# A change to a kernel

A Trainium2 kernel in raw Bass. Each change is traced through the code before it is run; then its result is given, and at the end why.

## The inputs

From the reference program:

~~~python
D_MODEL = 1024
BATCH = 1
SEQ = 256
DEPTH = 2
HEAD_DIM = 64
N_HEADS_A = 8
WIDTH_A = N_HEADS_A * HEAD_DIM
DILATION_PATTERNS = ((128, 1), (512, 4), (2048, 16))
ROPE_DIM = HEAD_DIM // 4
ROPE_THETA = 500000.0
N_HEADS_B = 8
WIDTH_B = N_HEADS_B * HEAD_DIM
DECAY_LORA = 64
ICLR_LORA = 64
GATE_LORA = 128
RWKV_LN_EPS = 64e-5
WIDTH_C = 512
CONV_WIDTH = 3
N_HEADS_D = 4
HEAD_DIM_D = 128
WIDTH_D = N_HEADS_D * HEAD_DIM_D
DN_CHUNK = 64
D_FF_DENSE = 2816
N_EXPERTS = 8
TOP_K = 2
D_FF_EXPERT = 3584
EVEN_IN = 3 * WIDTH_A + 3 * WIDTH_B
ODD_SPLITS = (WIDTH_C, 2 * WIDTH_C, 3 * WIDTH_C, 3 * WIDTH_C + 3 * WIDTH_D, 3 * WIDTH_C + 4 * WIDTH_D, 3 * WIDTH_C + 4 * WIDTH_D + 2 * N_HEADS_D)
ODD_IN = ODD_SPLITS[-1] + 2 * N_HEADS_D
NORM_EPS = 1e-6
NEG_INF = -1e30
kernel_name = "hybrid_dilated_rwkv7_conv_deltanet_moe"
~~~

The reference program's inputs, by name, type and shape:

~~~text
x: float32 [1, 256, 1024]
positions: int32 [1, 256]
ev_mix_norm: float32 [1, 1024]
ev_w_in: float32 [1, 1024, 3072]
ev_q_norm: float32 [1, 64]
ev_k_norm: float32 [1, 64]
ev_shift_mu: float32 [1, 2, 1536]
ev_lora_mu: float32 [1, 2, 1024]
ev_w0: float32 [1, 2, 512]
ev_w1: float32 [1, 2, 1024, 64]
ev_w2: float32 [1, 2, 64, 512]
ev_a0: float32 [1, 2, 512]
ev_a1: float32 [1, 2, 1024, 64]
ev_a2: float32 [1, 2, 64, 512]
ev_g1: float32 [1, 1024, 128]
ev_g2: float32 [1, 128, 512]
ev_k_k: float32 [1, 512]
ev_k_a: float32 [1, 512]
ev_r_k: float32 [1, 8, 64]
ev_ln_w: float32 [1, 512]
ev_ln_b: float32 [1, 512]
ev_w_out: float32 [1, 1024, 1024]
ev_ffn_norm: float32 [1, 1024]
ev_ffn_gate: float32 [1, 1024, 2816]
ev_ffn_up: float32 [1, 1024, 2816]
ev_ffn_down: float32 [1, 2816, 1024]
od_mix_norm: float32 [1, 1024]
od_w_in: float32 [1, 1024, 3600]
od_conv_c: float32 [1, 3, 512]
od_conv_dn: float32 [1, 3, 1536]
od_A_log: float32 [1, 2, 4]
od_dt_bias: float32 [1, 2, 4]
od_dn_norm: float32 [1, 128]
od_w_out: float32 [1, 1024, 1024]
od_ffn_norm: float32 [1, 1024]
od_router: float32 [1, 1024, 8]
od_moe_gate: float32 [1, 8, 1024, 3584]
od_moe_up: float32 [1, 8, 1024, 3584]
od_moe_down: float32 [1, 8, 3584, 1024]
~~~

## The kernel

This version passes the check below. Parts that the changes do not touch are left out, as marked.

~~~python
import numpy as np
import concourse.bass as bass
from concourse import mybir
from contextlib import ExitStack
F32 = mybir.dt.float32
F32R = mybir.dt.float32r
I32 = mybir.dt.int32
ACT = mybir.ActivationFunctionType
ALU = mybir.AluOpType
AX = mybir.AxisListType
ADD, SUB, MUL, MAX, MIN = ALU.add, ALU.subtract, ALU.mult, ALU.max, ALU.min
P = 128
D = 1024
SEQ = 256
TT = SEQ // P
KT = D // P
HA, DH = 8, 64
# ... lines 18 to 22 left out
NE = 8
ROPE_HALF = 8
# ... lines 25 to 27 left out
NEG = -1e30
UPTO = 4
SLOT = 4096
NSTAT = 3
HALF = 2048
NHALF = 7
NSTAGE = 3
EC = 512
# ... lines 36 to 43 left out
ACT_STEPS = {n: i + 1 for i, n in enumerate(
    "sin_rdy qk_std kk_std ln_std ba_sb sp_l ge_rdy on_std rt_exp".split())}
DVE_STEPS = {n: i + 1 for i, n in enumerate(
# ... lines 47 to 73 left out
def hybrid_trunk(nc, A, out):
    COL, NCOL = layout()
# ... lines 76 to 78 left out
    before, count, where = [None] * NSTAT, [0] * NSTAT, {}
# ... lines 80 to 83 left out
        before[s] = (kind, n)
# ... lines 85 to 91 left out
    with ctx:
# ... lines 93 to 99 left out
        x_sb = sb("x_sb", [P, TT, D])
        xn = sb("xn", [P, TT, D])
        arena = sb("arena", [P, 11272])
        eps_col = sb("eps_col", [P, 2])
        wsmall = sb("wsmall", [P, KT * 24])
        ba_w = wsmall[:, 0:KT * 16].rearrange("p (k n) -> p k n", k=KT)
        router_w = wsmall[:, KT * 16:KT * 24].rearrange("p (k n) -> p k n", k=KT)
        flag = sb("flag", [P, 1], I32)
        vecrows = sb("vecrows", [P, 2, P])
        cols = sb("cols", [P, NCOL])
        cmix = sb("cmix", [P, 24])
        ident = sb("ident", [P, P])
        ones = sb("ones", [P, P])
        bones = sb("bones", [P, P])
        head_ind = sb("head_ind", [P, 4, HA])
        tri = sb("tri", [P, 4, P])
# ... lines 116 to 129 left out
        with nc.sbuf_tensor("scr", [P, NSTAGE * 2 * HALF + KT * SEQ], F32) as scr:
# ... lines 131 to 138 left out
        hT = scr[:, NSTAGE * 2 * HALF:NSTAGE * 2 * HALF + KT * SEQ].rearrange("p (k s) -> p k s", k=KT)
        B = [ctx.enter_context(nc.psum_tensor(f"bank{i}", [P, 512], F32)) for i in range(8)]
# ... lines 141 to 154 left out
        ssq, sbias, std, rstd = sm.take(TT, 2), sm.take(TT), sm.take(TT), sm.take(TT)
        cosT, sinT = sm.take(TT, ROPE_HALF), sm.take(TT, ROPE_HALF)
        ang, red, freq = sm.take(TT, ROPE_HALF), sm.take(TT, ROPE_HALF), sm.take(ROPE_HALF)
# ... lines 158 to 162 left out
        cmid, emid, eend, sscale = sm.take(HA), sm.take(HA), sm.take(HA), sm.take(HA)
# ... lines 164 to 230 left out
        yTo, ktok, vto, osum = g_o4.take(KT, SEQ), g_o4.take(TT, 512), g_o4.take(TT, 512), g_o4.take(TT, 512)
# ... lines 232 to 245 left out
        prob, oh1, oh2, esc = sm.take(TT, NE), sm.take(TT, NE), sm.take(TT, NE), sm.take(TT, NE)
        gates_ext, rank_ext = sm.take(TT, NE + 1), sm.take(TT, NE + 1)
        gates, rank = gates_ext[:, :, 0:NE], rank_ext[:, :, 0:NE]
        asg, ew = sm.take(TT, NE), sm.take(NE)
        m1, m2, esum = sm.take(TT), sm.take(TT), sm.take(TT)
        cntf = sm.take(1)
# ... lines 252 to 259 left out
        stored = sem("stored")
        sp_pace = sem("sp_pace")
        act_step = sem("act_step")
        dve_step = sem("dve_step")
        dve_chain = sem("dve_chain")
# ... lines 265 to 270 left out
        std_rdy = sem("std_rdy")
        xn_rdy = sem("xn_rdy")
        xnT_ps = sem("xnT_ps")
        hT_act = sem("hT_act")
        hT_dve = sem("hT_dve")
        x_rdy = sem("x_rdy")
# ... lines 277 to 327 left out
        o_ps = sem("o_ps")
# ... lines 329 to 350 left out
        rt_ps, rank_ps, flag_rdy = (sem(n) for n in (
# ... lines 352 to 355 left out
        ey_sb, cmb_ps, cmb_sb = (sem(n) for n in ("ey_sb", "cmb_ps", "cmb_sb"))
# ... lines 357 to 398 left out
        def _(sp):
            def load(kind, n):
                s, prev, _ = where[kind, n]
                if prev:
                    sp.wait_ge(*used_up(*prev))
# ... lines 404 to 430 left out
                for dst, src in parts:
                    sp.dma_start(dst, src).then_inc(landed[s], 16)
            for a in range(TT):
                sp.dma_start(x_sb[:, a, :], A["x"][0, P * a:P * a + P, :]).then_inc(x_in[a], 16)
            sp.dma_start(vecrows[0:N0, 0, :], A["vecs"][0:N0, :]).then_inc(vec_in, 16)
            sp.dma_start(vecrows[0:N1, 1, :], A["vecs"][N0:N0 + N1, :]).then_inc(vec_in, 16)
# ... lines 437 to 440 left out
            sp.dma_start(rows[:, :], A["rows"].to_broadcast([P, A["rows"].shape[1]])).then_inc(rows_in, 16)
            sp.dma_start(wsmall[:, :], A["wsmall"]).then_inc(wsmall_in, 16)
            for kind, n, _ in chunks[2:]:
                load(kind, n)
            if UPTO >= 4:
                wg, wu, wd = (A[n][0] for n in ("od_moe_gate", "od_moe_up", "od_moe_down"))
                def expert_load(e, r):
                    kind, j, h = order[r]
                    v = ring[:, (r % NHALF) * HALF:(r % NHALF + 1) * HALF]
                    if kind == "down":
                        f0 = EC * j + EC // 2 * h
                        src = wd[e, f0:f0 + EC // 2, :].rearrange("o (k p) n -> p (o k) n", p=P)
                        v = v.rearrange("p (k n) -> p k n", k=EC // P // 2)
                    else:
                        src = (wg if kind == "gate" else wu)[e, D // 2 * h:D // 2 * h + D // 2,
                                                             EC * j:EC * j + EC].rearrange("o (k p) n -> p (o k) n", p=P)
                        v = v.rearrange("p (k n) -> p k n", k=KT // 2)
                    sp.dma_start(v, src).then_inc(landed_e[r % NHALF], 16)
                def expert_pass(ps):
                    for r in range(NHALF):
                        if ps:
                            sp.wait_ge(w_lo, NE * PER * ps - NHALF + r + 1)
                        elif r < 2 * NSTAT:
                            sp.wait_ge(*used_up(*before[r // 2]))
                        expert_load(slice(0, 1), r)
                    with sp.Fori(0, NE - 1) as i:
                        for r in range(NHALF, PER + NHALF):
                            sp.wait_ge(w_lo, i * PER + (NE * PER * ps + r - NHALF + 1))
                            if order[r % PER][1:] == (0, 0):
                                sp.sem_inc(sp_pace, 1)
                            expert_load(bass.ds(i + 1 if r >= PER else i, 1), r % PER)
# ... lines 472 to 484 stand in the diff
            def link(ins):
                chain[0] += 1
                ins.then_inc(pool_chain, 1)
                pool.wait_ge(pool_chain, chain[0])
            link(pool.memset(ident[:, :], 0.0))
            link(pool.affine_select(out=ident[:, :], in_=ident[:, :], compare_op=ALU.not_equal, fill=1.0, base=0,
                                    pattern=[[-1, P]], channel_multiplier=1))
            pool.sem_inc(ident_rdy, 1)
            link(pool.memset(ones[:, :], 1.0))
            link(pool.affine_select(out=bmask[:, :], in_=ones[:, 0:P // BLK], compare_op=ALU.is_ge, fill=0.0, base=0,
# ... lines 495 to 503 left out
            pool.affine_select(out=tri[:, 0, :], in_=ones[:, :], compare_op=ALU.is_gt, fill=0.0, base=0,
                               pattern=[[-1, P]], channel_multiplier=1)
            pool.affine_select(out=tri[:, 1, :], in_=ones[:, :], compare_op=ALU.is_gt, fill=0.0, base=0,
                               pattern=[[1, P]], channel_multiplier=-1)
            pool.affine_select(out=tri[:, 2, :], in_=ones[:, :], compare_op=ALU.is_ge, fill=0.0, base=0,
                               pattern=[[1, P]], channel_multiplier=-1)
            pool.affine_select(out=tri[:, 3, :], in_=ones[:, :], compare_op=ALU.is_ge, fill=0.0, base=0,
# ... lines 511 to 525 left out
            def level_masks(p, mats, blocks):
                Am = INVB[p][3]
                for lev in range(LEV0, NLEV):
                    for g in range(2):
                        if lev > LEV0:
                            pool.wait_ge(x_ps, inv_seq(p, lev - 1, g))
                        elif p % 4 == 0:
                            pool.wait_ge(dve_step, DVE_STEPS[blocks])
# ... lines 534 to 544 left out
        def _(act):
            chain = [0]
            def link(ins):
                chain[0] += 1
                ins.then_inc(act_chain, 1)
                act.wait_ge(act_chain, chain[0])
            def norm(ni, name):
                act.activation(sbias[:, 0:1], eps_col[:, 0:1], ACT.Sqrt)
                if ni == 0:
                    for a in range(TT):
                        act.wait_ge(x_in[a], 16)
                        link(act.activation(xn[:, a, :], x_sb[:, a, :], ACT.Square, accum_out=ssq[:, a, 0:1]))
                        act.activation(std[:, a:a + 1], ssq[:, a, 0:1], ACT.Sqrt, scale=1.0 / D,
                                       bias=eps_col[:, 0:1]).then_inc(std_rdy, 1)
                else:
                    for n in range(2):
                        for a in range(TT):
                            act.wait_ge(x_rdy, 4 * (ni - 1) + 2 * n + a + 1)
                            c = slice(512 * n, 512 * n + 512)
                            link(act.activation(xn[:, a, c], x_sb[:, a, c], ACT.Square, accum_out=ssq[:, a, n:n + 1]))
                            if n == 0:
                                act.activation(sbias[:, a:a + 1], ssq[:, a, 0:1], ACT.Identity, scale=1.0 / D,
                                               bias=eps_col[:, 0:1])
                            else:
                                act.activation(std[:, a:a + 1], ssq[:, a, 1:2], ACT.Sqrt, scale=1.0 / D,
                                               bias=sbias[:, a:a + 1]).then_inc(std_rdy, 1)
                if ni == 0:
                    act.wait_ge(cols_rdy, 1)
                if ni == 1:
                    for k in range(KT):
                        act.wait_ge(xnT_ps, 4 * ni + k // 2 + 1)
                        last = act.activation(x_h[:, k, :], B[k // 2][:, SEQ * (k % 2):SEQ * (k % 2) + SEQ], ACT.Copy,
                                              scale=cols[:, COL[name] + k:COL[name] + k + 1])
                        if k % 2:
                            last.then_inc(xh_rdy if k < KT - 1 else hT_act, 1)
                    return
                for k in range(KT // 2):
                    act.wait_ge(xnT_ps, 4 * ni + k // 2 + 1)
                    last = act.activation(hT[:, k, :], B[k // 2][:, SEQ * (k % 2):SEQ * (k % 2) + SEQ], ACT.Copy,
                                          scale=cols[:, COL[name] + k:COL[name] + k + 1])
                last.then_inc(hT_act, 1)
            act.wait_ge(eps_rdy, 1)
            norm(0, "ev_mix_norm")
            for i in range(6):
                act.wait_ge(qkv_ps, i + 1)
                act.activation(qkv[:, i % 2, 512 * (i // 2):512 * (i // 2) + 512], B[i][:, :],
                               ACT.Copy).then_inc(qkv_sb, 1)
            act.wait_ge(dve_step, DVE_STEPS["red_rdy"])
            act.activation(sinT, red, ACT.Sin)
            act.activation(cosT, ang, ACT.Sin).then_inc(act_step, 1)
            act.wait_ge(dve_step, DVE_STEPS["qk_sum"])
            act.activation(hsr, hs, ACT.Sqrt, scale=1.0 / DH, bias=eps_col[:, 0:1]).then_inc(act_step, 1)
# ... lines 597 to 604 left out
            for i in range(2):
                if i:
                    act.wait_ge(dve_step, DVE_STEPS["mix_rdy"])
                for z in range(2):
                    for j in range(4):
# ... lines 610 to 612 left out
                        src = B[3 + (m // 2) % 3][:, SEQ * (m % 2):SEQ * (m % 2) + SEQ]
                        act.activation((sw, ic)[i][:, z, j, :], src, ACT.Sigmoid,
                                       bias=cols[:, b:b + 1]).then_inc(wa_sb, 1)
# ... lines 616 to 665 left out
            for n, (p, odd) in enumerate(A_BANK):
                act.wait_ge(a_ps, n + 1)
                act.activation(Apair[:, p, odd], B[n][:, :].rearrange("p (u s) -> p u s", u=4),
                               ACT.Copy, scale=-1.0).then_inc(a_sb, 1)
# ... lines 670 to 672 left out
            for p in range(4):
                inv_copies(p)
                for g in range(2):
                    act.wait_ge(r_ps, 2 * p + g + 1)
                    act.activation(Rm[g], B[4 + g][:, 0:256].rearrange("p (u v) -> p u v", u=4), ACT.Copy,
                                   scale=-1.0).then_inc(r_sb, 1)
                for g in range(2):
                    act.wait_ge(u_ps, 2 * p + g + 1)
                    act.activation(Um[g], B[6 + g][:, 0:256].rearrange("p (u v) -> p u v", u=4),
                                   ACT.Copy).then_inc(u_sb, 1)
# ... lines 683 to 686 left out
            act.wait_ge(dve_step, DVE_STEPS["ln_sum"])
            act.activation(hsr[:, :, 0:8], hs[:, :, 0:8], ACT.Sqrt, scale=1.0 / DH,
                           bias=eps_col[:, 1:2]).then_inc(act_step, 1)
            for i in range(4):
                act.wait_ge(yT_ps, i + 1)
                act.activation(yT[:, 2 * i:2 * i + 2, :], B[i][:, :].rearrange("p (j s) -> p j s", j=2),
                               ACT.Copy).then_inc(yT_sb, 1)
            if UPTO >= 2:
                def piece_hi(q):
# ... lines 696 to 699 left out
                    act.activation(homes[q % NHOME], ring[:, v], ACT.Copy).then_inc(pc_hi, 1)
# ... lines 701 to 703 left out
                for q in range(NHOME, len(pieces) + NHOME):
# ... lines 705 to 709 left out
                    for n in piece_duties[q]:
# ... lines 711 to 713 left out
                        act.activation(hf_h[:, 2 * (n % 4):2 * (n % 4) + 2, :].rearrange("p f s -> p (f s)"),
                                       hf[:, n % 2, :], ACT.Copy).then_inc(hf_hi, 1)
            if UPTO >= 3:
# ... lines 717 to 720 left out
                act.activation(alpha, ba[:, :, 8:16], ACT.Copy).then_inc(act_step, 1)
                act.wait_ge(dve_step, DVE_STEPS["sp_y"])
                link(act.activation(gs, gs, ACT.Exp, scale=-1.0))
                act.activation(ea, alog_row, ACT.Exp)
                act.activation(gs, gs, ACT.Ln, bias=1.0).then_inc(act_step, 1)
                def od_copies(m0, m1):
                    for m in range(m0, m1):
                        act.wait_ge(cv_ps, m + 1)
                        dst = cbx[:, 2 * m:2 * m + 2, :] if m < 6 else qkvr[:, 2 * m - 12:2 * m - 10, :]
                        act.activation(dst, B[m % 4][:, :].rearrange("p (t s) -> p t s", t=2),
                                       ACT.Copy).then_inc(cv_sb, 1)
# ... lines 732 to 735 left out
                def od_length(i):
                    for n in range(2):
                        act.wait_ge(l2_ps, 2 * i + n + 1)
                        act.activation(xn[:, i, 512 * n:512 * n + 512], B[(6, 0)[i] + n][:, :], ACT.Sqrt,
                                       bias=eps_col[:, 0:1]).then_inc(l2_std, 1)
                od_copies(0, 5)
                act.wait_ge(dve_step, DVE_STEPS["gc_rdy"])
                act.activation(ge, gt, ACT.Exp).then_inc(act_step, 1)
# ... lines 744 to 754 left out
                for c in range(TT):
                    act.wait_ge(kk2_ps, c + 1)
                    act.activation(kkm[c], B[c][:, :].rearrange("p (u s) -> p u s", u=4), ACT.Copy)
                    act.activation(kqm[c], B[2 + c][:, :].rearrange("p (u s) -> p u s", u=4),
                                   ACT.Copy).then_inc(kk2_sb, 1)
                for i in range(4):
                    act.wait_ge(tk_ps, i + 1)
                    act.activation((ktok, vto)[i // 2][:, i % 2, :], B[4 + i][:, :], ACT.Copy).then_inc(tk_sb, 1)
                for p in range(4, 6):
                    for g in range(2):
                        i = 2 * (p - 4) + g
                        act.wait_ge(dd_rdy, i + 1)
                        last = act.activation(attn[p - 4][g], attn[p - 4][g], ACT.Exp)
                        if g == 0:
                            last = act.activation(Do[p - 4], Do[p - 4], ACT.Exp, scale=-1.0)
                        last.then_inc(dd_exp, 1)
                for g in range(2):
                    act.activation(qe[g], B[6 + g][:, :].rearrange("p (u s) -> p u s", u=4), ACT.Exp)
                    act.activation(ke[g], B[6 + g][:, :].rearrange("p (u s) -> p u s", u=4),
                                   ACT.Exp).then_inc(qe_exp, 1)
                for p in range(4, 6):
                    inv_copies(p)
                    for g in range(2):
                        act.wait_ge(ou_ps, 2 * (p - 4) + g + 1)
                        act.activation(Uo[g], B[6 + g][:, :].rearrange("p (u s) -> p u s", u=4),
                                       ACT.Copy).then_inc(ou_sb, 1)
                act.wait_ge(dve_step, DVE_STEPS["on_sum"])
                act.activation(hsr[:, :, 0:4], hs[:, :, 0:4], ACT.Sqrt, scale=1.0 / DHD,
# ... lines 783 to 796 stand in the diff
                    for n in range(2):
                        act.activation(ysb[:, 512 * n:512 * n + 512], B[4 + n][:, :], ACT.Copy).then_inc(ey_sb, 1)
                def expert(ps, i, at):
                    first = at == 0
                    def duty(what, j):
                        if what == "tokens":
                            for r in range(2):
                                act.wait_ge(xg_sb, i * 2 + 2 * (at + NE * ps) + r + 1)
                                act.activation(xgs[:, 0, 4 * r:4 * r + 4, :], xg[:, 4 * r:4 * r + 4, :],
                                               ACT.Copy).then_inc(x_hi, 1)
# ... lines 807 to 809 left out
                        elif what == "gates":
                            act.wait_ge(st_ps, i + (at + NE * ps + 1))
                            act.activation(selgT, B[3][:, 0:TT * P], ACT.Copy).then_inc(st_sb, 1)
# ... lines 813 to 815 left out
                        elif what == "turned":
                            act.wait_ge(ht_ps, i * NC_E + (NC_E * (at + NE * ps) + 1 + j))
                            act.activation(ehs[:, j % 2, 0], B[6 + j % 2][:, :].rearrange("p (k s) -> p k s", k=4),
                                           ACT.Copy).then_inc(ht_hi, 1)
                    for r in range(PER + 1):
                        for what, j in duties[r]:
                            duty(what, j)
                        if r < PER:
# ... lines 824 to 826 left out
                            act.activation(wst[:, r % NSTAGE, 0, :], ring[:, (r % NHALF) * HALF:(r % NHALF + 1) * HALF],
                                           ACT.Copy).then_inc(w_hi, 1)
# ... lines 829 to 834 left out
                act.wait_ge(flag_rdy, 1)
# ... lines 836 to 838 left out
        def _(dve):
            chain = [0]
            def link(ins):
                chain[0] += 1
                ins.then_inc(dve_chain, 1)
                dve.wait_ge(dve_chain, chain[0])
            def norm(ni, name):
                for a in range(TT):
                    dve.wait_ge(std_rdy, TT * ni + a + 1)
                    link(dve.reciprocal(rstd[:, a:a + 1], std[:, a:a + 1]))
                    dve.tensor_scalar(xn[:, a, :], x_sb[:, a, :], rstd[:, a:a + 1], None, MUL).then_inc(xn_rdy, 1)
                if ni == 1:
                    for k in range(KT):
                        if k < KT - 2:
                            dve.wait_ge(xh_rdy, k // 2 + 1)
                        else:
                            dve.wait_ge(hT_act, ni + 1)
                        dve.scalar_tensor_tensor(x_l[:, k, :], B[k // 2][:, SEQ * (k % 2):SEQ * (k % 2) + SEQ],
                                                 cols[:, COL[name] + k:COL[name] + k + 1], x_h[:, k, :].bitcast(F32),
                                                 MUL, SUB).then_inc(xl_rdy if k < KT - 1 else hT_dve, 1)
                    return
                for k in range(KT // 2, KT):
                    dve.wait_ge(xnT_ps, 4 * ni + k // 2 + 1)
                    last = dve.tensor_scalar(hT[:, k, :], B[k // 2][:, SEQ * (k % 2):SEQ * (k % 2) + SEQ],
                                             cols[:, COL[name] + k:COL[name] + k + 1], None, MUL)
                last.then_inc(hT_dve, 1)
                dve.wait_ge(hT_dve, ni + 1)
                dve.wait_ge(hT_act, ni + 1)
            dve.memset(eps_col[:, 0:1], NORM_EPS)
            dve.memset(eps_col[:, 1:2], LN_EPS).then_inc(eps_rdy, 1)
# ... lines 869 to 873 left out
            dve.tensor_copy(cols[:, N0:NCOL], B[7][:, P:P + N1]).then_inc(cols_rdy, 1)
# ... lines 875 to 899 left out
            dve.tensor_tensor(amask, amask, mw1, ADD).then_inc(mask_rdy, 1)
# ... lines 901 to 1149 left out
            def residual(layer):
                for n in range(2):
                    for a in range(TT):
                        dve.wait_ge(o_ps, 4 * layer + 2 * n + a + 1)
                        v = x_sb[:, a, 512 * n:512 * n + 512]
                        dve.tensor_tensor(v, B[4 + 2 * n + a][:, :], v, ADD).then_inc(x_rdy, 1)
                dve.wait_ge(x_rdy, 4 * layer + 4)
# ... lines 1157 to 1180 left out
            if UPTO >= 3:
# ... lines 1182 to 1209 left out
                def od_conv(k0, k1):
# ... lines 1211 to 1214 left out
                    if k1 % 4 == 0:
                        dve.tensor_copy(cntf, gt[:, 0, 0:1]).then_inc(conv_rdy, 1)
                def od_square(i):
                    dve.wait_ge(silu_rdy, i + 1)
                    v = qkvc[:, 4 * i:4 * i + 4, :].rearrange(flat)
                    dve.tensor_tensor(xn[:, i, :], v, v, MUL).then_inc(l2_sq, 1)
# ... lines 1221 to 1267 left out
                dve.wait_ge(dve_step, DVE_STEPS["blk2_rdy"])
# ... lines 1269 to 1278 left out
                for p in range(4, 6):
# ... lines 1280 to 1297 left out
                    for g in range(2):
                        z, c = INV[p][g]
                        if p == 4:
                            dve.wait_ge(ou_sb, g + 1)
                            dve.wait_ge(act_step, ACT_STEPS["ge_rdy"])
                            dve.tensor_tensor(Ug[g], Uo[g], ge[:, c, 4 * z:4 * z + 4].unsqueeze(2).to_broadcast(
# ... lines 1304 to 1306 left out
                    for g in range(2):
# ... lines 1308 to 1311 left out
                        else:
                            dve.tensor_tensor(osum[:, c, :], B[4 + g][:, :], osum[:, c, :], ADD).then_inc(oo_sb, 1)
                dve.wait_ge(oo_sb, 4)
                w2 = xn[:, :, 0:512]
                link(dve.tensor_tensor(w2, osum, osum, MUL))
                o4 = "p a (h d) -> p a h d"
                dve.tensor_reduce(hs[:, :, 0:4], w2.rearrange(o4, h=4), AX.X, ADD).then_inc(dve_step, 1)
                dve.wait_ge(act_step, ACT_STEPS["on_std"])
                link(dve.reciprocal(hsr[:, :, 0:4], hsr[:, :, 0:4]))
                dve.wait_ge(z_sb, 2)
                link(dve.tensor_tensor(osum, osum, zt, MUL))
                for a in range(TT):
                    v = osum[:, a, :].rearrange("p (h d) -> p h d", h=4)
# ... lines 1325 to 1367 stand in the diff
                        dve.tensor_scalar(sel[:, a, :], iot[:, :], rank_ext[:, a, e], None, ALU.is_equal)
                        last = dve.tensor_scalar(selg[:, a, :], iot[:, :], rank_ext[:, a, e],
                                                 gates_ext[:, a, e], ALU.is_equal, MUL)
                    last.then_inc(sel_rdy, 1)
                def combine(ps, i, at):
                    for q in range(4):
                        dve.wait_ge(cmb_ps, i * 4 + (4 * (at + NE * ps) + q + 1))
                        v = x_sb[:, q % 2, 512 * (q // 2):512 * (q // 2) + 512]
                        dve.tensor_tensor(v, B[4 + q][:, :], v, ADD).then_inc(cmb_sb, 1)
                def expert(ps, i, at):
                    def duty(what, j):
                        if what == "tokens":
                            for r in range(2):
                                dve.wait_ge(xg_ps, i * 2 + (2 * at + 2 * (NE + 1) * ps + r + 1))
                                dve.tensor_tensor(xg[:, 4 * r:4 * r + 4, :],
                                                  B[1 + 2 * r][:, :].rearrange("p (k s) -> p k s", k=4),
                                                  cols[:, fw + 4 * r:fw + 4 * r + 4].unsqueeze(2).to_broadcast([P, 4, P]),
                                                  MUL).then_inc(xg_sb, 1)
                            for r in range(2):
                                v = slice(4 * r, 4 * r + 4)
# ... lines 1388 to 1390 left out
                        elif what == "gates":
                            if at:
                                combine(ps, i, 0)
                        elif what == "select":
                            dve.wait_ge(st_ps, i + (at + NE * ps + 1))
                            select(bass.ds(i + (at + 1), 1) if at else slice(1, 2))
# ... lines 1397 to 1407 left out
                            duty(what, j)
                        if r < PER:
                            dve.wait_ge(w_hi, i * PER + (PER * (at + NE * ps) + r + 1))
                            dve.tensor_tensor(wst[:, r % NSTAGE, 1, :], ring[:, (r % NHALF) * HALF:(r % NHALF + 1) * HALF],
                                              wst[:, r % NSTAGE, 0, :].bitcast(F32), SUB).then_inc(w_lo, 1)
                def all_experts(ps):
                    expert(ps, 0, 0)
                    with dve.Fori(0, NE - 1) as i:
# ... lines 1416 to 1421 stand in the diff
                with dve.If(dve.value_load(flag[0:1, 0:1], min_val=0, max_val=1) > 0):
# ... lines 1423 to 1429 stand in the diff
                s, _, cnt = where[kind, n]
                pe.wait_ge(landed[s], cnt)
                return ring[:, s * SLOT:(s + 1) * SLOT]
            def norm(ni):
                for a in range(TT):
                    pe.wait_ge(xn_rdy, TT * ni + a + 1)
                    for k in range(KT):
                        last = pe.transpose(B[k // 2][:, SEQ * (k % 2) + P * a:SEQ * (k % 2) + P * a + P],
                                            xn[:, a, P * k:P * k + P], ident[:, :])
                        if a == TT - 1 and k % 2:
                            last.then_inc(xnT_ps, 1)
                if ni == 1:
                    return
                pe.wait_ge(hT_act, ni + 1)
                pe.wait_ge(hT_dve, ni + 1)
            pe.wait_ge(ident_rdy, 1)
            pe.wait_ge(vec_in, 32)
            pe.transpose(B[7][:, 0:N0], vecrows[0:N0, 0, :], ident[0:N0, 0:N0])
            pe.transpose(B[7][:, P:P + N1], vecrows[0:N1, 1, :], ident[0:N1, 0:N1]).then_inc(vec_tp, 1)
            norm(0)
            pe.wait_ge(cols_rdy, 1)
            for n in range(3):
                w = weights("ev_in", n)
                w8 = w.rearrange("p (k n) -> p k n", k=KT)
                for a in range(TT):
                    for k in range(KT):
                        last = pe.matmul(B[2 * n + a][:, :], hT[:, k, P * a:P * a + P], w8[:, k, :],
                                         start=(k == 0), stop=(k == KT - 1))
                    last.then_inc(qkv_ps, 1)
            for n in range(3, 6):
                w = weights("ev_in", n)
                w8 = w.rearrange("p (k n) -> p k n", k=KT)
# ... lines 1462 to 1494 left out
            pe.wait_ge(dve_step, DVE_STEPS["qk_rdy"])
# ... lines 1496 to 1537 left out
            pe.wait_ge(dve_step, DVE_STEPS["mix_rdy"])
# ... lines 1539 to 1638 left out
            for p, (z, c) in enumerate(RW):
# ... lines 1640 to 1650 left out
                for g in range(2):
                    for q in range(2):
# ... lines 1653 to 1656 left out
                        for i in range(2):
                            u, h = 2 * q + i, 4 * g + 2 * q + i
                            last = pe.matmul(B[4 + g][:, DH * u:DH * u + DH], scg[g][:, u, 0, :],
                                             vv[:, DH * h:DH * h + DH], start=(p < 2), stop=True,
                                             skip_group_check=True)
# ... lines 1662 to 1669 left out
                for g in range(2):
# ... lines 1671 to 1679 left out
                    for q in range(2):
# ... lines 1681 to 1684 left out
                        for i in range(2):
                            u, h = 2 * q + i, 4 * g + 2 * q + i
                            o = B[4 + g][:, DH * u:DH * u + DH]
                            pe.matmul(o, scg[g][:, u, 1, :], vv[:, DH * h:DH * h + DH], start=(p < 2), stop=False,
                                      skip_group_check=True)
                            last = pe.matmul(o, scg[g][:, u, 2, :], Um[g][:, u, :], start=False, stop=True,
                                             skip_group_check=True)
# ... lines 1692 to 1696 left out
            def out_projection(layer, kind):
                lhs = yT if layer == 0 else yTo
                for n in range(2):
                    w8 = weights(kind, n).rearrange("p (k n) -> p k n", k=KT)
                    for a in range(TT):
                        for k in range(KT):
                            last = pe.matmul(B[4 + 2 * n + a][:, :], lhs[:, k, P * a:P * a + P], w8[:, k, :],
                                             start=(k == 0), stop=(k == KT - 1))
                        last.then_inc(o_ps, 1)
# ... lines 1706 to 1767 left out
            if UPTO >= 3:
                norm(2)
                pe.wait_ge(wsmall_in, 16)
                pe.wait_ge(x_rdy, 8)
# ... lines 1772 to 1776 left out
                def od_in(n):
                    w8 = weights("od_in", n).rearrange("p (k n) -> p k n", k=KT)
# ... lines 1779 to 1794 left out
                pe.wait_ge(dve_step, DVE_STEPS["g_rdy"])
# ... lines 1796 to 1803 left out
                pe.wait_ge(dve_step, DVE_STEPS["gc_rdy"])
# ... lines 1805 to 1808 left out
                w8 = weights("od_in", 6).rearrange("p (k n) -> p k n", k=KT)
# ... lines 1810 to 1814 left out
                pe.wait_ge(dve_step, DVE_STEPS["qk2_rdy"])
# ... lines 1816 to 1847 left out
                for p in range(4, 6):
# ... lines 1849 to 1874 left out
                            last.then_inc(os_ps, 1)
                    for g in range(2):
                        z, c = INV[p][g]
                        pe.wait_ge(ou_sb, 2 * (p - 4) + g + 1)
                        pe.wait_ge(msk_rdy, 24 + (g + 1 if p == 4 else 2 + 2 * g + 1))
                        for u in range(4):
                            o = B[4 + g][:, P * u:P * u + P]
                            if p == 5:
# ... lines 1883 to 1913 stand in the diff
                    pe.matmul(o, hi, wl, start=False, stop=False)
                    return pe.matmul(o, lo, wh, start=False, stop=stop)
                def gather(ps, i, at):
                    pe.wait_ge(sel_rdy, i + (at + (NE + 1) * ps + 1))
                    for k in range(KT):
                        for a in range(TT):
                            last = pe.matmul(B[1 + 2 * (k // 4)][:, P * (k % 4):P * (k % 4) + P],
                                             xn[:, a, P * k:P * k + P], sel[:, a, :], start=(a == 0), stop=(a == TT - 1))
# ... lines 1922 to 1929 left out
                def expert(ps, i, at):
# ... lines 1931 to 1943 left out
                    def turn(j):
                        pe.wait_ge(eh_rdy, i * NC_E + (NC_E * (at + NE * ps) + 1 + j))
                        if j == 0 and at:
                            pe.wait_ge(cmb_sb, i * 4 + 4 * (at + NE * ps))
                        for k in range(EC // P):
                            last = pe.transpose(B[6 + j % 2][:, P * k:P * k + P], ehr[:, j % 2, P * k:P * k + P],
                                                ident[:, :])
                        last.then_inc(ht_ps, 1)
                    def down(j):
                        pe.wait_ge(ht_lo, i * NC_E + (NC_E * (at + NE * ps) + 1 + j))
                        for h in range(2):
                            r = at_half["down", j, h]
                            pe.wait_ge(w_lo, i * PER + (PER * (at + NE * ps) + r + 1))
                            for n in range(2):
                                for k in range(2):
                                    last = product(B[4 + n][:, :], ehs[:, j % 2, 0, 2 * h + k, :],
                                                   ehs[:, j % 2, 1, 2 * h + k, :], r,
                                                   slice(D * k + 512 * n, D * k + 512 * n + 512),
                                                   j == 0 and h == 0 and k == 0, j == NC_E - 1 and h == 1 and k == 1)
                            last.then_inc(half_ps, 1)
                    for j in range(NC_E):
                        project("gate", j)
                        if j == 0:
                            if at:
                                combine(ps, i, at - 1)
                            for a in range(TT):
                                last = pe.transpose(B[3][:, P * a:P * a + P], selg[:, a, :], ident[:, :])
                            last.then_inc(st_ps, 1)
                        else:
                            turn(j - 1)
                        project("up", j)
                        if j:
                            down(j - 1)
                    turn(NC_E - 1)
# ... lines 1978 to 1983 stand in the diff
                        expert(ps, i, 1)
                    combine(ps, NE - 1, 0)
                pe.sem_inc(half_ps, NSTAGE)
                all_experts(0)
                pe.wait_ge(flag_rdy, 1)
                with pe.If(pe.value_load(flag[0:1, 0:1], min_val=0, max_val=1) > 0):
                    all_experts(1)
_INS = ["x", "positions", "ev_w_in", "ev_w1", "ev_w2", "ev_a1", "ev_a2", "ev_g1", "ev_g2", "ev_w_out", "ev_ffn_gate",
# ... lines 1992 to 1999 left out
def kernel(**inputs):
# ... lines 2001 to 2008 left out
    out = nc.dram_tensor("out_x", (1, SEQ, D), F32, kind="ExternalOutput").ap()
# ... lines 2010 to 2012 left out
~~~

## The check

Each version is built for the chip and then run in the instruction-level simulator with its race detector on. The run must end, and the outputs must be finite and agree with the reference within bounds. A version can fail by a data race, a semaphore race, a deadlock, NaN or inf, wrong values, a read of memory that it has not written, or a refusal by the build. The simulator fills memory that was never written with NaN and refuses most reads of bytes that still belong to an earlier tile. The race detector takes semaphore waits and drains, with what follows from them, as order. Queue order serves between TensorE's matmuls and transposes, except in the row-tile case below; on another engine it does not order a compute instruction's write after an earlier compute instruction's read, whatever the distance. It also counts as data races, when nothing orders them, two engines on one PSUM bank and 32-partition quadrant, reads included; two matmuls from different row tiles of one tiling mode into one bank and quadrant; and two Pool instructions in which different Q7 cores both read or both write the same 16 partitions, the cores being counted from each operand's start partition. A wait on an engine's compute instruction covers its earlier compute instructions. Most reads of SBUF or PSUM bytes last written under another tensor's name are refused, padding included.

## Change 1, to the kernel above

~~~diff
--- before.py
+++ after.py
@@ -472,13 +472,18 @@
                     for r in range(NHALF, PER):
                         sp.wait_ge(w_lo, (NE - 1) * PER + NE * PER * ps + r - NHALF + 1)
                         expert_load(slice(NE - 1, NE), r)
+                def store(ps):
+                    for q in range(4):
+                        c = slice(512 * (q // 2), 512 * (q // 2) + 512)
+                        sp.wait_ge(cmb_sb, 4 * NE * (ps + 1) - 3 + q)
+                        sp.dma_start(out[0, P * (q % 2):P * (q % 2) + P, c], x_sb[:, q % 2, c]).then_inc(stored, 16)
+                    sp.wait_ge(stored, 64 * (ps + 1))
                 expert_pass(0)
+                store(0)
                 sp.wait_ge(flag_rdy, 1)
                 with sp.If(sp.value_load(flag[0:1, 0:1], min_val=0, max_val=1) > 0):
                     expert_pass(1)
-            sp.wait_ge(x_rdy, 4 * UPTO)
-            sp.dma_start(out.rearrange("b (a p) n -> p (b a) n", p=P), x_sb[:, :, :]).then_inc(stored, 16)
-            sp.wait_ge(stored, 16)
+                    store(1)
         @block.gpsimd
         def _(pool):
             chain = [0]
@@ -783,14 +788,38 @@
                                bias=eps_col[:, 0:1]).then_inc(act_step, 1)
                 for i in range(2):
                     act.wait_ge(yd_ps, i + 1)
-                    act.activation(yTo[:, 4 + 2 * i:6 + 2 * i, :], B[i][:, :].rearrange("p (j s) -> p j s", j=2),
+                    act.activation(yTo[:, 4 + 2 * i:6 + 2 * i, :], B[4 + i][:, :].rearrange("p (j s) -> p j s", j=2),
                                    ACT.Copy).then_inc(yd_sb, 1)
             if UPTO >= 4:
-                norm(3, "od_ffn_norm")
+                act.activation(sbias[:, 0:1], eps_col[:, 0:1], ACT.Sqrt)
+                fw = COL["od_ffn_norm"]
+                def square(n, a):
+                    act.wait_ge(x_rdy, 8 + 2 * n + a + 1)
+                    c = slice(512 * n, 512 * n + 512)
+                    link(act.activation(xn[:, a, c], x_sb[:, a, c], ACT.Square, accum_out=ssq[:, a, n:n + 1]))
+                    if n == 0:
+                        act.activation(sbias[:, a:a + 1], ssq[:, a, 0:1], ACT.Identity, scale=1.0 / D,
+                                       bias=eps_col[:, 0:1])
+                    else:
+                        act.activation(std[:, a:a + 1], ssq[:, a, 1:2], ACT.Sqrt, scale=1.0 / D,
+                                       bias=sbias[:, a:a + 1]).then_inc(std_rdy, 1)
+                def router_tokens(n):
+                    act.wait_ge(xnT_ps, 12 + 2 * n + 1)
+                    for k in range(2):
+                        last = act.activation(hT[:, 4 * n + k, :], B[4 + 2 * n][:, SEQ * k:SEQ * k + SEQ], ACT.Copy,
+                                              scale=cols[:, fw + 4 * n + k:fw + 4 * n + k + 1])
+                    last.then_inc(hT_act, 1)
+                square(0, 0)
+                square(0, 1)
+                router_tokens(0)
+                square(1, 0)
+                router_tokens(1)
+                square(1, 1)
+                act.activation(sscale[:, 0:1], eps_col[:, 0:1], ACT.Exp)
                 act.wait_ge(dve_step, DVE_STEPS["rt_max"])
                 for a in range(TT):
-                    last = act.activation(prob[:, a, :], B[7][:, NE * a:NE * a + NE], ACT.Exp, bias=m2[:, a:a + 1],
-                                          accum_out=esum[:, a:a + 1])
+                    last = act.activation(prob[:, a, :], B[0][:, NE * a:NE * a + NE], ACT.Exp, bias=m2[:, a:a + 1],
+                                          scale=rstd[:, a:a + 1])
                 last.then_inc(act_step, 1)
                 def result(ps, i):
                     act.wait_ge(half_ps, used_half(i, ps, PER - 1))
@@ -1325,43 +1354,58 @@
                     link(dve.tensor_tensor(v, v, hsr[:, a, 0:4].unsqueeze(2).to_broadcast([P, 4, P]), MUL))
                     last = dve.tensor_tensor(v, v, dn_row.unsqueeze(1).to_broadcast([P, 4, P]), MUL)
                 last.then_inc(dve_step, 1)
-                residual(2)
+                fw = COL["od_ffn_norm"]
+                def add(n, a):
+                    dve.wait_ge(o_ps, 8 + 2 * n + a + 1)
+                    v = x_sb[:, a, 512 * n:512 * n + 512]
+                    dve.tensor_tensor(v, B[2 * n + a][:, :], v, ADD).then_inc(x_rdy, 1)
+                def router_tokens(n):
+                    dve.wait_ge(xnT_ps, 12 + 2 * n + 2)
+                    for k in range(2, 4):
+                        last = dve.tensor_scalar(hT[:, 4 * n + k, :], B[5 + 2 * n][:, SEQ * (k - 2):SEQ * (k - 2) + SEQ],
+                                                 cols[:, fw + 4 * n + k:fw + 4 * n + k + 1], None, MUL)
+                    last.then_inc(hT_dve, 1)
+                add(0, 0)
+                add(0, 1)
+                add(1, 0)
+                router_tokens(0)
+                add(1, 1)
+                router_tokens(1)
             if UPTO >= 4:
-                norm(3, "od_ffn_norm")
+                for a in range(TT):
+                    dve.wait_ge(std_rdy, TT * 3 + a + 1)
+                    link(dve.reciprocal(rstd[:, a:a + 1], std[:, a:a + 1]))
+                dve.wait_ge(x_rdy, 12)
+                for a in range(TT):
+                    dve.tensor_scalar(xn[:, a, :], x_sb[:, a, :], rstd[:, a:a + 1], None, MUL).then_inc(xn_rdy, 1)
                 dve.memset(gates_ext[:, :, NE:NE + 1], 0.0)
                 dve.memset(rank_ext[:, :, NE:NE + 1], -1.0)
                 for e in range(NE):
                     dve.memset(ew[:, e:e + 1], float(NE - e))
                 dve.wait_ge(rt_ps, 1)
-                lg = B[7][:, 0:TT * NE].rearrange("p (a e) -> p a e", a=TT)
+                lg = B[0][:, 0:TT * NE].rearrange("p (a e) -> p a e", a=TT)
                 link(dve.tensor_reduce(m1, lg, AX.X, MAX))
-                dve.tensor_scalar(m2, m1, -1.0, None, MUL).then_inc(dve_step, 1)
-                dve.wait_ge(act_step, ACT_STEPS["rt_exp"])
-                link(dve.reciprocal(esum, esum))
-                link(dve.tensor_tensor(prob, prob, esum.unsqueeze(2).to_broadcast([P, TT, NE]), MUL))
+                dve.scalar_tensor_tensor(m2, m1, -1.0, rstd, MUL, MUL).then_inc(dve_step, 1)
                 def best(src, m, oh):
-                    link(dve.tensor_reduce(m, src, AX.X, MAX))
                     link(dve.tensor_tensor(esc, src, m.unsqueeze(2).to_broadcast([P, TT, NE]), ALU.is_equal))
                     link(dve.tensor_tensor(esc, esc, ew.unsqueeze(1).to_broadcast([P, TT, NE]), MUL))
                     link(dve.tensor_reduce(esum, esc, AX.X, MAX))
                     link(dve.tensor_tensor(oh, esc, esum.unsqueeze(2).to_broadcast([P, TT, NE]), ALU.is_equal))
-                best(prob, m1, oh1)
-                link(dve.scalar_tensor_tensor(gates, oh1, -2.0, prob, MUL, ADD))
-                best(gates, m2, oh2)
-                link(dve.tensor_tensor(esum, m1, m2, ADD))
+                best(lg, m1, oh1)
+                link(dve.scalar_tensor_tensor(gates, oh1, NEG, lg, MUL, ADD))
+                link(dve.tensor_reduce(m1, gates, AX.X, MAX))
+                best(gates, m1, oh2)
+                dve.tensor_tensor(asg, oh1, oh2, ADD).then_inc(dve_step, 1)
+                dve.wait_ge(dve_step, DVE_STEPS["as_rdy"])
+                dve.wait_ge(act_step, ACT_STEPS["rt_exp"])
+                link(dve.tensor_tensor(gates, asg, prob, MUL))
+                link(dve.tensor_reduce(esum, gates, AX.X, ADD))
                 link(dve.reciprocal(esum, esum))
-                link(dve.tensor_tensor(m1, m1, esum, MUL))
-                link(dve.tensor_tensor(m2, m2, esum, MUL))
-                link(dve.tensor_tensor(esc, oh1, m1.unsqueeze(2).to_broadcast([P, TT, NE]), MUL))
-                link(dve.tensor_tensor(gates, oh2, m2.unsqueeze(2).to_broadcast([P, TT, NE]), MUL))
-                link(dve.tensor_tensor(gates, gates, esc, ADD))
-                dve.tensor_tensor(asg, oh1, oh2, ADD).then_inc(dve_step, 1)
+                link(dve.tensor_tensor(gates, gates, esum.unsqueeze(2).to_broadcast([P, TT, NE]), MUL))
                 dve.wait_ge(rank_ps, 1)
-                link(dve.scalar_tensor_tensor(rank, B[6][:, 0:16].rearrange("p (a e) -> p a e", a=TT), 1.0, asg,
+                link(dve.scalar_tensor_tensor(rank, B[4][:, 0:16].rearrange("p (a e) -> p a e", a=TT), 1.0, asg,
                                               ADD, MUL))
                 link(dve.tensor_scalar(rank, rank, -1.0, None, ADD))
-                link(dve.tensor_reduce(cntf, B[6][:, 16:24], AX.X, MAX))
-                dve.tensor_scalar(flag[:, :], cntf, float(P), None, ALU.is_gt).then_inc(flag_rdy, 1)
                 fw = COL["od_ffn_norm"]
                 def select(e):
                     for a in range(TT):
@@ -1416,6 +1460,8 @@
                         expert(ps, i, 1)
                     combine(ps, NE - 1, 0)
                 select(slice(0, 1))
+                link(dve.tensor_reduce(cntf, B[4][:, 16:24], AX.X, MAX))
+                dve.tensor_scalar(flag[:, :], cntf, float(P), None, ALU.is_gt).then_inc(flag_rdy, 1)
                 all_experts(0)
                 link(dve.tensor_scalar(rank, rank, float(P), None, SUB))
                 dve.wait_ge(flag_rdy, 1)
@@ -1423,7 +1469,6 @@
                     dve.wait_ge(xg_ps, 2 * (NE + 1))
                     select(slice(0, 1))
                     all_experts(1)
-                dve.memset(ang[:, 0, 0:1], 0.0).then_inc(x_rdy, 4)
         @block.tensor
         def _(pe):
             def weights(kind, n):
@@ -1883,31 +1928,58 @@
                                 pe.matmul(o, qe[g][:, u, :], S0o[z][:, u, :], start=True, stop=False)
                             last = pe.matmul(o, attn[p - 4][g][:, u, :], Uo[g][:, u, :], start=(p == 4), stop=True)
                         last.then_inc(oo_ps, 1)
+                def od_half(n, a, half):
+                    w8 = weights("od_out", n).rearrange("p (k n) -> p k n", k=KT)
+                    for k in range(4 * half, 4 * half + 4):
+                        last = pe.matmul(B[2 * n + a][:, :], yTo[:, k, P * a:P * a + P], w8[:, k, :],
+                                         start=(k == 0), stop=(k == KT - 1))
+                    if half:
+                        last.then_inc(o_ps, 1)
+                def router_tokens(n):
+                    pe.wait_ge(x_rdy, 8 + 2 * n + 2)
+                    for a in range(TT):
+                        for k in range(4 * n, 4 * n + 4):
+                            last = pe.transpose(B[4 + k // 2][:, SEQ * (k % 2) + P * a:SEQ * (k % 2) + P * a + P],
+                                                x_sb[:, a, P * k:P * k + P], ident[:, :])
+                            if a == TT - 1 and k % 2:
+                                last.then_inc(xnT_ps, 1)
+                def logits(n):
+                    pe.wait_ge(hT_act, 4 + n)
+                    pe.wait_ge(hT_dve, 4 + n)
+                    for a in range(TT):
+                        for k in range(4 * n, 4 * n + 4):
+                            last = pe.matmul(B[0][:, NE * a:NE * a + NE], hT[:, k, P * a:P * a + P], router_w[:, k, :],
+                                             start=(a == 0 and k == 0), stop=(k == KT - 1), skip_group_check=True)
+                    return last
+                pe.wait_ge(dve_step, DVE_STEPS["yc_rdy"])
+                for n in range(2):
+                    for a in range(TT):
+                        od_half(n, a, 0)
                 pe.wait_ge(dve_step, DVE_STEPS["yd_rdy"])
                 for i in range(2):
                     for jj in range(2):
                         for a in range(TT):
                             k = 2 * i + jj
-                            last = pe.transpose(B[i][:, SEQ * jj + P * a:SEQ * jj + P * a + P],
+                            last = pe.transpose(B[4 + i][:, SEQ * jj + P * a:SEQ * jj + P * a + P],
                                                 osum[:, a, P * k:P * k + P], ident[:, :])
                     last.then_inc(yd_ps, 1)
                 pe.wait_ge(yd_sb, 2)
-                pe.wait_ge(dve_step, DVE_STEPS["yc_rdy"])
-                out_projection(2, "od_out")
+                od_half(0, 0, 1)
+                od_half(0, 1, 1)
+                od_half(1, 0, 1)
+                router_tokens(0)
+                od_half(1, 1, 1)
+                logits(0)
+                router_tokens(1)
             if UPTO >= 4:
-                norm(3)
-                pe.wait_ge(x_rdy, 12)
-                for a in range(TT):
-                    for k in range(KT):
-                        last = pe.matmul(B[7][:, NE * a:NE * a + NE], hT[:, k, P * a:P * a + P], router_w[:, k, :],
-                                         start=(k == 0), stop=(k == KT - 1))
-                last.then_inc(rt_ps, 1)
+                logits(1).then_inc(rt_ps, 1)
                 pe.wait_ge(dve_step, DVE_STEPS["as_rdy"])
-                pe.matmul(B[6][:, 0:8], tri[:, 1, :], asg[:, 0, :], start=True, stop=True)
-                pe.matmul(B[6][:, 8:16], tri[:, 1, :], asg[:, 1, :], start=True, stop=False)
-                pe.matmul(B[6][:, 8:16], ones[:, :], asg[:, 0, :], start=False, stop=True)
-                pe.matmul(B[6][:, 16:24], ones[:, :], asg[:, 0, :], start=True, stop=False)
-                pe.matmul(B[6][:, 16:24], ones[:, :], asg[:, 1, :], start=False, stop=True).then_inc(rank_ps, 1)
+                pe.matmul(B[4][:, 16:24], ones[:, :], asg[:, 1, :], start=True, stop=False, skip_group_check=True)
+                pe.matmul(B[4][:, 0:16], tri[:, 1, :], asg.rearrange("p a e -> p (a e)"), start=False, stop=False,
+                          skip_group_check=True)
+                pe.matmul(B[4][:, 8:24].rearrange("p (a e) -> p a e", a=2), ones[:, :],
+                          asg[:, 0:1, :].to_broadcast([P, 2, NE]), start=False, stop=True,
+                          skip_group_check=True).then_inc(rank_ps, 1)
                 def product(o, hi, lo, r, cols_, start, stop):
                     wh, wl = (wst[:, r % NSTAGE, t, cols_] for t in range(2))
                     pe.matmul(o, hi, wh, start=start, stop=False)
@@ -1978,6 +2050,8 @@
                     gather(ps, i, at + 1)
                     down(NC_E - 1)
                 def all_experts(ps):
+                    if ps == 0:
+                        pe.wait_ge(xn_rdy, TT * 4)
                     gather(ps, 0, 0)
                     expert(ps, 0, 0)
                     with pe.Fori(0, NE - 1) as i:
~~~

### Trace

1. The hunks in order.
- SP: the single final store becomes `store(ps)`, four DMAs of x_sb quarters. It waits on cmb_sb and counts `stored` to 64 per pass.
- ACT, yd copies: the source moves from B[0], B[1] to B[4], B[5].
- ACT, norm(3): replaced by `square` and `router_tokens`, with hT filled from B[4] and B[6]. The exp now reads B[0] with scale=rstd and has no accum_out.
- DVE: `residual(2)` becomes `add` on banks B[0..3], interleaved with `router_tokens` from B[5] and B[7]. xn normalisation no longer feeds the router. Logits are read as `lg` in B[0]. `best` now runs on lg, and rank is read from B[4]. The flag computation moves after `select`.
- DVE, end: the memset that raised x_rdy by 4 is removed.
- PE: `od_half` writes B[0..3], the transposes of yd and x_sb go to B[4..7], logits go to B[0], and rank goes to B[4]. There is one new wait on xn_rdy.

2. Store. Each expert adds 4 to cmb_sb, so a pass of NE = 8 ends at 32. `4 * NE * (ps + 1) - 3 + q` gives 29, 30, 31, 32 for pass 0 and 61..64 for pass 1. The quarter (q % 2, q // 2) matches the order in `combine`. Could a pass 1 combine overwrite x_sb while store(0) still reads it? SP passes `sp.wait_ge(stored, 64 * (ps + 1))` before it issues expert_pass(1). The DVE combine waits on cmb_ps, whose matmuls depend on w_lo, w_hi and weights loaded by that later pass. The chain orders the write after the read. The removed `sp.wait_ge(x_rdy, 4 * UPTO)` was the printed user of the last four increments, and the largest remaining printed x_rdy wait is 12.

3. Output projection, first half. PE writes B[0..3] after yc_rdy, before yd_rdy. The earlier readers of those banks include the ACT copies into kkm and kqm. PE has since waited on ou_sb, which ACT raises later in its queue, and that covers them. Other users in the inverse stage, and the place of yc_rdy, are in lines left out. yd transposes land in B[4], B[5]. DVE's reads of those banks for osum precede yd_rdy, which PE waits for. This closes as far as printed lines go.

4. The interleave, run by hand. Before it o_ps = 8, x_rdy = 8, xnT_ps = 12, hT_act = hT_dve = 3.
- PE finishes (0,0), (0,1), (1,0), so o_ps = 11. DVE adds three, so x_rdy = 11.
- PE `router_tokens(0)` needs x_rdy 10 and raises xnT_ps to 13 and 14. ACT's wait is 13 and DVE's is 14, and both are met.
- PE `od_half(1, 1, 1)` makes o_ps 12. `logits(0)` needs hT_act 4 and hT_dve 4, each raised by one router_tokens(0).
- DVE `add(1, 1)` makes x_rdy 12, and PE `router_tokens(1)` needs 12. xnT_ps then reaches 15 and 16, which are ACT's and DVE's waits. `logits(1)` needs 5 and 5.
- ACT squares need 9, 10, 11, 12 in queue order. ACT reaches router_tokens(1) before square(1, 1), and both waits depend only on DVE and PE work that does not wait for that square.
No cycle appears.

5. Banks inside it. ACT reads B[4] and B[6], while DVE reads B[5] and B[7]. PE has left B[4] when xnT_ps is 13, since a = 1, k = 1 is its last write there. B[0] was drained by add(0, 0) before `pe.wait_ge(x_rdy, 8 + 2 * n + 2)`, so logits(0) may overwrite it. yd copies in B[4], B[5] are finished by `pe.wait_ge(yd_sb, 2)`.

6. Accumulation bits. `start=(a == 0 and k == 0)` clears bank B[0] once. The a = 1 columns 8:16 then find clear bits and overwrite, as the Trainium skill's PSUM page states for a matmul without `first_mm`. In B[4], the first rank matmul clears the bank and writes 16:24. The tri product overwrites 0:16, and the ones product adds asg[0] to 8:16 and 16:24. The values equal the old ones.

7. xn and rstd. ACT writes squares into xn, and DVE overwrites xn after std_rdy 7 and 8, which cover all four squares. PE's gather waits `xn_rdy` at TT * 4 = 8, and four norms of two give 8. Scaling by rstd is moved into the exp: exp(rstd * lg - rstd * m1). Top-2 order is unchanged by a positive per-token factor, and gates are divided by the sum of the two selected probabilities, as before mathematically. `oh1 * NEG + lg` stays finite.

8. Logits in B[0]: who reads them, and when? DVE issues
`dve.scalar_tensor_tensor(m2, m1, -1.0, rstd, MUL, MUL).then_inc(dve_step, 1)`, which is rt_max. ACT then passes `act.wait_ge(dve_step, DVE_STEPS["rt_max"])` and runs two activations on `B[0][:, NE * a:NE * a + NE]`.
DVE, with no wait on ACT, goes on to `best(lg, m1, oh1)`. Its first instruction reads `src` = lg, the same B[0], all 128 partitions. Four linked instructions later, `scalar_tensor_tensor(gates, oh1, NEG, lg, MUL, ADD)` reads B[0] again.
Is there an order between these reads? The links use dve_chain and order DVE only against itself. `dve.wait_ge(act_step, ACT_STEPS["rt_exp"])` comes only after asg is written, behind both lg reads. ACT's only wait here is rt_max, which precedes both. Nothing orders them in either direction.
The old text waited for rt_exp straight after rt_max, and its `best` worked on prob in SBUF. That separation is gone.

9. Severity. The PSUM page of the Trainium skill says ScalarE and VectorE on one bank and quadrant collide even for read against read, with wrong data as the usual result. The check counts it as a data race. Both readers become ready at the same event, so it does not depend on an unlikely schedule.

10. Remaining places. The flag read of B[4] after `select` precedes DVE's w_lo increments, on which PE's first `down` into B[4] depends. Gather writes B[1] and B[3] only. Which banks `project` uses is left out, but its weights need w_lo too. The final flag and rank subtraction bring no new reader.

11. Weighing. Counts, bits and values close, and no deadlock is seen. The unordered ACT and DVE reads of bank B[0] between rt_max and rt_exp stand on every schedule. The forecast is that the race detector reports a PSUM bank conflict there.

Verdict before the run: it fails with a data race (chance of passing: 4 in 100).

### Result

The version failed with a data race.

~~~text
PsumBankConflict: PSUM bank conflict (core 0): Activation READ(bank0) and the earlier DVE READ(bank0) both use PSUM bank 0, partitions 0-31, and nothing orders them: the earlier instruction is DVE instruction #687 and engine Activation is only synchronized with DVE instructions through #686.
Prior Instruction I-3927 : DVE TensorTensor out=[dt.float32@small_set+452:[[768, 128], [1, 16]]] in=[dt.float32@bank0_set:[[512, 128], [1, 16]], dt.float32@small_set+528:[[768, 128], [1, 2], [0, 8]]] op=AluOpType.is_equal  update:S[dve_chain]++1
Current Instruction I-1758 : ACT Activation wait:S[dve_step]>=21 out=[dt.float32@small_set+404:[[768, 128], [1, 8]]] in=[dt.float32@bank0_set:[[512, 128], [1, 8]], dt.float32@small_set+530:[[768, 128], [1, 1]], dt.float32@small_set+8:[[768, 128], [1, 1]], 0] func=ActivationFunctionType.Exp 
~~~

## Trying a fix

Step 8 of the trace found this fault. DVE #687, the TensorTensor is_equal, is the first read of `lg` in `best`; #686 is the `m2` instruction that signals rt_max, the 21 ACT waits for. The second `lg` read, in `scalar_tensor_tensor(gates, ...)`, has the same fault.

~~~diff
--- before.py
+++ after.py
@@ -1385,5 +1385,6 @@
                 dve.wait_ge(rt_ps, 1)
                 lg = B[0][:, 0:TT * NE].rearrange("p (a e) -> p a e", a=TT)
-                link(dve.tensor_reduce(m1, lg, AX.X, MAX))
+                link(dve.tensor_copy(gates, lg))
+                link(dve.tensor_reduce(m1, gates, AX.X, MAX))
                 dve.scalar_tensor_tensor(m2, m1, -1.0, rstd, MUL, MUL).then_inc(dve_step, 1)
                 def best(src, m, oh):
@@ -1392,6 +1393,6 @@
                     link(dve.tensor_reduce(esum, esc, AX.X, MAX))
                     link(dve.tensor_tensor(oh, esc, esum.unsqueeze(2).to_broadcast([P, TT, NE]), ALU.is_equal))
-                best(lg, m1, oh1)
-                link(dve.scalar_tensor_tensor(gates, oh1, NEG, lg, MUL, ADD))
+                best(gates, m1, oh1)
+                link(dve.scalar_tensor_tensor(gates, oh1, NEG, gates, MUL, ADD))
                 link(dve.tensor_reduce(m1, gates, AX.X, MAX))
                 best(gates, m1, oh2)
~~~

DVE now reads bank 0 only in the linked copy, which is complete before rt_max lets ACT read it. `best` and the masking use `gates` in SBUF, free until then, so exp and selection may still overlap. No semaphore count or allocation changes, and the fp32 logits are copied unchanged. The remaining risk is a second fault in the store, the rank products or left-out lines, none of which the failing run may have reached. Chance of passing: 85 in 100.

The patched version passed the check.

The pass confirms that the copy into `gates` removes the conflict and that no second fault shows; the patched version was not run on a chip. It cures the fault, keeps the overlap of exp and selection, and costs one more DVE instruction. The forecast's "No semaphore count or allocation changes" is false: the added `link` raises dve_chain once more. Waiting for rt_exp before `best` would also serve, but gives up that overlap.

## Why change 1 failed

The rule that decides is the check's and the PSUM page's of the Trainium skill: two engines on one bank and quadrant collide, reads included. The page measured ScalarE reads against VectorE reads raising the error, mostly with wrong data, so a chip would be at risk too (this kernel on a chip: not run). Before the change DVE waited for rt_exp directly after rt_max, and `best` worked on prob in SBUF.

The trace in hindsight. Step 8 decided it, with the exact pair and the missing wait. In step 6 the sentence "The tri product overwrites 0:16, and the ones product adds asg[0] to 8:16 and 16:24" holds against the code. Recounting the semaphores of steps 2, 4 and 7 gives the same values. Step 3 rested in part on left-out lines (the place of yc_rdy, the inverse stage), and step 10 on the unprinted banks of `project`. The patched version keeps the interleave, the bank moves and the store, so the check accepts those; the trace named no second fault, and none showed.

To carry over. When a change moves or drops a wait between two engines that use PSUM, or moves an operand into PSUM, list every bank and quadrant that both engines read or write after their last common event. Check that the waits, with what follows from them, order each such pair, two reads included.
